# A change to a kernel

A Trainium2 kernel in raw Bass. Each change is traced through the code before it is run; then its result is given, and at the end why.

## The inputs

From the reference program:

~~~python
D_MODEL = 2048
BATCH = 1
SEQ = 256
DEPTH = 1
N_MIXERS = 2
EPS = 1e-6
ML_HEADS = 8
ML_DQK = 128
ML_DV = 256
ML_CHUNK = 64
GATE_CAP = 15.0
SW_HEADS = 32
SW_KV_HEADS = 4
SW_HEAD_DIM = 64
SW_WINDOW = 128
SW_BLOCK = 128
D_FF = 5632
CONV_WIDTH = 3
kernel_name = "hybrid_mlstm_swa_convffn_adaln"
_drawn_inputs = setup_inputs
def setup_inputs(seed: int = 0) -> dict:
    key = jax.random.key(seed)
    ks = jax.random.split(key, 24)
    D, F = D_MODEL, D_FF
    H = ML_HEADS
    ml_in = 2 * H * ML_DQK + 2 * H * ML_DV + 2 * H
    sw_in = (SW_HEADS + 2 * SW_KV_HEADS) * SW_HEAD_DIM
    def nrm(k, shape, scale):
        return jax.random.normal(k, shape, jnp.float32) * scale
    f_bias = jnp.linspace(3.0, 6.0, H, dtype=jnp.float32)
    gate_bias = jnp.concatenate([nrm(ks[4], (H,), 0.1), f_bias + nrm(ks[5], (H,), 0.1)])
    return {
        "x": nrm(ks[0], (BATCH, SEQ, D), 1.0),
        "c": nrm(ks[1], (BATCH, D), 1.0),
        "l0_w_mod": nrm(ks[2], (D, 6 * D), 0.5 * D ** -0.5),
        "l0_b_mod": nrm(ks[3], (6 * D,), 0.01),
        "l0_w_in": nrm(ks[6], (D, ml_in), D ** -0.5),
        "l0_gate_bias": gate_bias,
        "l0_h_norm": 1.0 + nrm(ks[7], (H * ML_DV,), 0.02),
        "l0_w_out": nrm(ks[8], (H * ML_DV, D), (H * ML_DV) ** -0.5),
        "l0_w_up": nrm(ks[9], (D, 2 * F), D ** -0.5),
        "l0_conv_w": nrm(ks[10], (CONV_WIDTH, 2 * F), CONV_WIDTH ** -0.5),
        "l0_conv_b": nrm(ks[11], (2 * F,), 0.01),
        "l0_w_down": nrm(ks[12], (F, D), F ** -0.5),
        "l1_w_mod": nrm(ks[13], (D, 6 * D), 0.5 * D ** -0.5),
        "l1_b_mod": nrm(ks[14], (6 * D,), 0.01),
        "l1_w_qkv": nrm(ks[15], (D, sw_in), D ** -0.5),
        "l1_q_norm": 1.0 + nrm(ks[16], (SW_HEAD_DIM,), 0.02),
        "l1_k_norm": 1.0 + nrm(ks[17], (SW_HEAD_DIM,), 0.02),
        "l1_sinks": nrm(ks[18], (SW_HEADS,), 1.0),
        "l1_w_out": nrm(ks[19], (SW_HEADS * SW_HEAD_DIM, D), (SW_HEADS * SW_HEAD_DIM) ** -0.5),
        "l1_w_up": nrm(ks[20], (D, 2 * F), D ** -0.5),
        "l1_conv_w": nrm(ks[21], (CONV_WIDTH, 2 * F), CONV_WIDTH ** -0.5),
        "l1_conv_b": nrm(ks[22], (2 * F,), 0.01),
        "l1_w_down": nrm(ks[23], (F, D), F ** -0.5),
    }
def setup_inputs(seed=0):
    import zlib
    import numpy as np
    out = dict(_drawn_inputs(seed))
    spreads = {}
    factors = {'l0_b_mod': 4.938, 'l0_h_norm': 78.974, 'l0_conv_b': 87.613}
    for name, (base, spread) in spreads.items():
        noise = np.random.default_rng([zlib.crc32(name.encode()), seed]).standard_normal(out[name].shape)
        drawn = base * np.exp(spread * noise) if base else spread * noise
        out[name] = __import__('jax').numpy.asarray(drawn.astype(out[name].dtype))
    for name, factor in factors.items():
        out[name] = (out[name] * factor).astype(out[name].dtype)
    return out
~~~

## The kernel

This version passes the check below. Parts that the changes do not touch are left out, as marked.

~~~python
import concourse.bass as bass
from concourse import mybir
from contextlib import ExitStack
def hybrid_mlstm_convffn_adaln_kernel(nc, x_d, c_d, w_mod, b_mod, w_in, gate_bias, h_norm, w_out,
                                      w_up, conv_w, conv_b, w_down, out_d):
    f32 = mybir.dt.float32
    f32r = mybir.dt.float32r
    ALU = mybir.AluOpType
    ACT = mybir.ActivationFunctionType
    ds = bass.ds
    P = 128
    SEQ, D = x_d.shape[1], x_d.shape[2]
    TB = SEQ // P
    KT = D // P
    H = gate_bias.shape[0] // 2
    DV = h_norm.shape[0] // H
# ... lines 17 to 21 left out
    QUARTER = 512
# ... lines 23 to 25 left out
    K_FIRST = 6
    PAIRS = (K_FIRST // 2, (KT - K_FIRST) // 2)
    PASS = ([("V", j) for j in range(4)] + [("O", j) for j in range(4)]
# ... lines 29 to 31 left out
    STRIPS = len(PASS[0])
    V_PASS1 = STRIPS * PAIRS[0]
    V_VO = V_PASS1 + 4 * PAIRS[1]
    V_OUT = V_PASS1 + STRIPS * PAIRS[1]
# ... lines 36 to 43 left out
    N_UNITS = u
    F_TILE = [0, 16, 32]
    OUT_ORDER = [(0, 0), (0, 1), (0, 2), (1, 0), (1, 1), (1, 2), (0, 3), (1, 3)] \
# ... lines 47 to 57 stand in the diff
                              36, 38)] \
        + [V_OUT + f for f in (2, 4, 5, 7, 9, 10, 12, 13, 15, 17, 19, 21, 23, 26, 28)]
    assert len(MOD_SLOT) == 3 * KT
# ... lines 61 to 74 left out
    with ExitStack() as ctx:
        def sem(name):
            return ctx.enter_context(nc.semaphore(name))
        KB = 1024
        BASE = (nc.sbuf_base + 63) // 64 * 64
        def place(name, shape, offset, dt=f32):
            return nc.alloc_sbuf_tensor_at(name, shape, dt, offset=BASE + offset)
# ... lines 82 to 84 left out
        m0 = place("m0", [P, 8, 2 * M0_COLS], 0)
# ... lines 86 to 89 left out
        acc = place("acc", [P, 2, D], 80 * KB)
# ... lines 91 to 94 left out
        hm_hi, hm_lo = hm[:, :, 0, :], hm[:, :, 1, :]
        hm_full = place("hm_full", [P, KT, 2, SEQ], 120 * KB)
        xnT = hm_full[:, :, 1, :]
        mod_wide = place("mod_wide", [P, 2, D], 136 * KB)
        o_acc = place("o_acc", [P, H, TB, DV], 152 * KB)
        o_hi = place("o_hi", [P, KT * SEQ], 152 * KB, f32r)
# ... lines 101 to 105 left out
        V_END = 168 * KB + 4 * H * TB * (DV + 1)
# ... lines 107 to 111 left out
        tail = V_END + 16 * KB
# ... lines 113 to 135 left out
        ident = place("ident", [P, P], tail)
        ones = place("ones", [P, P], tail + 512)
        wg = place("wg", [P, 4, 4, 4 * H], tail + 2 * KB, f32r)
        ones_r = place("ones_r", [P, P], tail + KB, f32r)
        g1_hi = place("g1_hi", [P, QUARTER], 116 * KB, f32r)
# ... lines 141 to 146 stand in the diff
        y_tmp = place("y_tmp", [P, TB, QUARTER], tail + 2 * KB)
        cT = place("cT", [P, KT], tail + 6144)
        hnT = place("hnT", [P, KT], tail + 6208)
        cvT = place("cvT", [P, 4 * 2 * FT], tail + 6272)
        scale_p = place("scale_p", [P, KT], tail + 7680)
        shift_p = place("shift_p", [P, KT], tail + 7744)
        small = place("small", [P, 14, TB], tail + 7808)
# ... lines 154 to 156 left out
        ps = ctx.enter_context(nc.psum_tensor("ps", [P, 8, 512], f32))
        m_rows_d = nc.dram_tensor("m_rows", [H, SEQ], f32, kind="Internal").ap()
        c_in, hn_in, cv_in, gb_in = sem("c_in"), sem("hn_in"), sem("cv_in"), sem("gb_in")
        sp_began = sem("sp_began")
# ... lines 161 to 168 stand in the diff
        half_in = [sem(f"half_in{s}") for s in range(8)]
        raw_in = [sem(f"raw_in{s}") for s in range(4)]
        raw_done = sem("raw_done")
        w_hi_made = sem("w_hi_made")
# ... lines 173 to 180 left out
        colsum_done = sem("colsum_done")
        silu_c = sem("silu_c")
        params_T = sem("params_T")
        params_made = sem("params_made")
        sc_made = sem("sc_made")
# ... lines 186 to 192 left out
        y_last, z_made, diag_made, rstd_row, t_made = (sem("y_last"), sem("z_made"), sem("diag_made"),
                                                       sem("rstd_row"), sem("t_made"))
        hm_hi_made, hm_scaled, hm_made = sem("hm_hi_made"), sem("hm_scaled"), sem("hm_made")
# ... lines 196 to 225 left out
        RAW0 = 8
        SUM_BANK = (3, 0)
        def m0_adds(i):
            return (1,) if i % 2 == 0 else (0, 1)
        def m0_added(i):
            return sum(len(m0_adds(j)) for j in range(i + 1)), sum(2 - len(m0_adds(j)) for j in range(i + 1))
# ... lines 232 to 246 left out
        def strip_of(vh):
            n = int(vh >= V_PASS1)
            m, kp = divmod(vh - n * V_PASS1, PAIRS[n])
# ... lines 250 to 255 stand in the diff
                buf = v if kind == "V" else o_acc
                return [buf[:, 2 * j:2 * j + 2, t, 0:DV] for t in range(TB)]
            f = (H if kind == "Q" else 0) + 4 * j
            return [kq_rows[:, f:f + 4, t, :] for t in range(TB)]
        def bank_heads(n, m, b):
            heads = 2 if PASS[n][m - n * STRIPS][0] in "VO" else 4
# ... lines 262 to 272 left out
        def b_src(w, row, col):
            return w[ds(row, 4 * P), ds(col, QUARTER)].rearrange("(k p) n -> p k n", p=P)
        block = ctx.enter_context(nc.Block())
        @block.sync
        def _(sp):
            def load(use, src, shape_k, plus=0):
                if use < U_OUT + 3:
                    sp.wait_ge(raw_done, RAW0 + V_OUT - 6 + 2 * (use - U_OUT) + 2)
                else:
                    if use == U_OUT + 3:
                        sp.wait_ge(mod_done, 2 + MOD_WIDE)
                    sp.wait_ge(raw_done, plus * 2 + 2 * use + 2)
                sp.sem_inc(sp_began, 1)
                dst = raw[:, use % 4, :].rearrange("p (k n) -> p k n", k=shape_k)
                sp.dma_start(dst, src).then_inc(raw_in[use % 4], 16)
            def load_mod(m, tile, col, plus=0):
                k = m - MODS_ALONE
                dst, landed, _ = mod_place(k)
                if MOD_WIDE + 2 <= k < MOD_WIDE + 4:
                    sp.wait_ge(half_done, V_OUT)
                elif MOD_WIDE + 4 <= k < 3 * KT:
                    sp.wait_ge(mod_done, k - 1)
                elif k >= MOD_WIDE or k < K_THREE + 2:
                    sp.wait_ge(mod_done, k + 1)
                elif k == K_THREE + 2:
                    sp.wait_ge(raw_done, RAW0 + V_SIX)
                else:
                    sp.wait_ge(mod_done, 2 + k - 3 + 1)
                sp.sem_inc(sp_began, 1)
                sp.dma_start(dst, w_mod[mod_rows(tile), col:col + D]).then_inc(landed, 16)
            def wait_m0(i):
                added, summed = m0_added(i)
                sp.wait_ge(m0_used, added)
                sp.wait_ge(m0_summed, summed)
            def load_m0(i):
# ... lines 308 to 313 stand in the diff
            def load_m1(i):
                n, rows = i // KT, (i % KT) * P
                if i < 3:
                    sp.wait_ge(xn_made, TB)
                elif i < 6:
                    wait_m0((14, 14, 15)[i - 3])
                else:
                    sp.wait_ge(m1_used, i - 5)
                col = MOD_ORDER[n] + M0_COLS
                sp.dma_start(m1[i % 6][:], w_mod[rows:rows + P, col:col + M1_COLS])\
                  .then_inc(m1_in[i % 6], 16)
            def load_half(vh):
                n, m, kp = strip_of(vh)
                kind, j = PASS[n][m - n * STRIPS]
                col = STRIP_COL[kind] + QUARTER * j
                if vh < 8:
                    wait_m0((8, 9, 9, 10, 11, 11, 12, 13)[vh])
                elif vh < V_SIX + 6:
                    sp.wait_ge(raw_done, RAW0 + vh - 8 + 1)
                else:
                    sp.wait_ge(raw_done, RAW0 + vh - 6 + 1)
                sp.dma_start(raw_half(vh)
                             .rearrange("p (k n) -> p k n", k=2),
                             w_in[2 * kp * P:2 * (kp + 1) * P, col:col + QUARTER]
                             .rearrange("(k p) n -> p k n", p=P)).then_inc(half_in[vh % 8], 16)
            def load_due_mods(vh):
                for k in range(3 * KT):
                    if MOD_LOAD[k] == vh:
                        if k < 2:
                            sp.wait_ge(m1_used, 2 * KT)
# ... lines 344 to 347 left out
            sp.dma_start(c_rows[:], c_d[0, :].rearrange("(k p) -> k p", p=P)).then_inc(c_in, 16)
            for t in range(TB):
                sp.dma_start(x[:, t, :], x_d[0, t * P:(t + 1) * P, :]).then_inc(x_in[t], 16)
# ... lines 351 to 360 left out
            for r in range(16):
                load_due_mods(V_OUT + 2 * r)
                load_due_mods(V_OUT + 2 * r + 1)
                if r == 10:
                    sp.wait_ge(hT_ready, H)
                    for t in range(TB):
                        sp.dma_start(x[:, t, :], x_d[0, t * P:(t + 1) * P, :]).then_inc(x_in[t], 16)
# ... lines 368 to 373 left out
            def load_g2(tile, plus=0):
                sp.wait_ge(mod_done, 2 + 3 * KT + tile + plus)
                sp.sem_inc(sp_began, 1)
# ... lines 377 to 385 left out
            for r in range(4):
                sp.wait_ge(raw_done, RAW0 + V_UP + 5 + r)
# ... lines 388 to 403 left out
            with sp.Fori(0, CHUNKS[2] // 2) as i:
# ... lines 405 to 407 left out
            for q in range(4):
                for t in range(TB):
                    sp.wait_ge(x_added, 2 + 2 * (4 + q) + t + 1)
                    sp.dma_start(out_d[0, t * P:(t + 1) * P, q * QUARTER:(q + 1) * QUARTER],
                                 x[:, t, q * QUARTER:(q + 1) * QUARTER]).then_inc(out_stored, 16)
            sp.wait_ge(out_stored, 16 * 4 * TB)
        @block.gpsimd
        def _(pool):
            pool.sem_inc(raw_done, RAW0)
# ... lines 417 to 422 left out
            nc.gpsimd.affine_select(out=ident[:], in_=ident[:], compare_op=ALU.not_equal, fill=1.0,
                                    base=0, pattern=[[-1, P]], channel_multiplier=1)\
                     .then_inc(consts_made, 1)
# ... lines 426 to 431 stand in the diff
                col = MOD_ORDER[n]
                pool.dma_start(acc[0:1, n % 2, :], b_mod[col:col + D].rearrange("(a n) -> a n", a=1))\
                    .then_inc(acc_ready[n % 2], 16)
            pool.wait_ge(sq_made, TB)
            nc.gpsimd.tensor_scalar(ms, ss, 1.0 / D, EPS, ALU.mult, ALU.add).then_inc(ms_made, 1)
            pool.wait_ge(ms_made, 1)
            nc.gpsimd.tensor_tensor(rstd, ms, minus_half, ALU.pow).then_inc(rstd_made, 1)
            pool.wait_ge(colsum_done, 4)
            clear_acc(2)
            pool.wait_ge(colsum_done, 6)
            clear_acc(3)
            pool.wait_ge(consts_made, 4)
            nc.gpsimd.tensor_copy(ones_r[:], ones[:]).then_inc(ones_r_made, 1)
# ... lines 445 to 447 left out
            for n in range(4):
                for j in range(2):
# ... lines 450 to 454 left out
                    nc.gpsimd.tensor_tensor(lo, src, hi.bitcast(f32), ALU.subtract).then_inc(wg_made, 1)
# ... lines 456 to 483 left out
            def add_y(i):
                for t in range(TB):
                    pool.wait_ge(y_scaled, 4 + 2 * i + t + 1)
                    part = x[:, t, ds(i * QUARTER, QUARTER)]
                    nc.gpsimd.tensor_tensor(part, part, y_tmp[:, t, :], ALU.add).then_inc(x_added, 1)
# ... lines 489 to 493 left out
            pool.wait_ge(colsum_done, 10)
# ... lines 495 to 497 left out
            for n, tiles in enumerate(CHUNKS):
                with pool.Fori(0, tiles // 2) as i:
                    for k in range(2):
# ... lines 501 to 504 left out
                        nc.gpsimd.tensor_tensor(act_full[:, k, :], conv_gate[:, k, :],
                                                conv_val[:, k, :], ALU.mult).then_inc(prod_made, 1)
# ... lines 507 to 512 left out
        def _(act):
            def split_hi(v, plus=0):
# ... lines 515 to 520 left out
                nc.scalar.activation(w_hi[:, v % 4, :], raw_half(v), ACT.Copy).then_inc(w_hi_made, 1)
            def first_hi(c):
                act.wait_ge(half_done, V_UP + c - 3)
                if c < 4:
                    act.wait_ge(raw_in[c], 16 * ((V_UP - V_OUT) // 8 + 1))
                nc.scalar.activation(w_hi[:, c % 4, :], raw_half(V_UP + FIRST_HALVES[c]), ACT.Copy)\
                         .then_inc(w_hi_made, 1)
# ... lines 528 to 550 left out
            def modulate_hi(n, first, last):
                for k in range(first, last):
                    nc.scalar.activation(hm_hi[:, k, :], xnT[:, k, :], ACT.Identity,
                                         bias=shift_p[:, k:k + 1], scale=scale_p[:, k:k + 1])\
                             .then_inc(hm_hi_made, 1)
# ... lines 556 to 566 left out
            nc.scalar.activation(cT[:], ps[:, 0, 0:KT], ACT.Copy).then_inc(params_made, 1)
# ... lines 568 to 577 left out
            nc.scalar.activation(hnT[:], ps[:, 1, 0:KT], ACT.Copy).then_inc(params_made, 1)
            act.wait_ge(params_T, 3)
            nc.scalar.activation(cvT[:], ps[:, 2, 0:4 * 2 * FT], ACT.Copy).then_inc(params_made, 1)
            copy_xT0()
            def scale_shift(n, count, src, out, plus_one):
                act.wait_ge(colsum_done, count)
                if plus_one:
                    nc.scalar.activation(out, src, ACT.Copy, bias=1.0).then_inc(sc_made, 1)
                else:
                    nc.scalar.activation(out, src, ACT.Copy).then_inc(sc_made, 1)
# ... lines 588 to 591 left out
            def seed_strip(m):
                if m == STRIPS:
                    act.wait_ge(evac0, 2 * (STRIPS - 1))
                elif m == STRIPS + 1:
                    act.wait_ge(evac0, 2 * STRIPS)
                else:
                    act.wait_ge(evac1, 2 * (m - 1 - STRIPS))
# ... lines 599 to 607 left out
            def gates(e):
# ... lines 609 to 618 left out
                if e == -2:
# ... lines 620 to 623 left out
                    act.wait_ge(consts_made, 4)
# ... lines 625 to 637 left out
            def copy_kqT(s):
# ... lines 639 to 641 left out
                for b in range(2):
                    nc.scalar.activation(kq[:, f + 2 * b:f + 2 * b + 2, :],
                                         ps[:, b, :].rearrange("p (f t) -> p f t", f=2), ACT.Copy)\
# ... lines 645 to 652 stand in the diff
                modulate_hi(0, 2 * g, 2 * g + 2)
                if g == 1:
                    split_hi(2)
            act.wait_ge(xT_copied, KT // 2)
            for p in range(V_PASS1):
                slot_hi(p)
                if p and p % PAIRS[0] == 0:
                    store_strip(p // PAIRS[0] - 1)
                    if p // PAIRS[0] == STRIPS - 1:
                        seed_strip(STRIPS)
                if p == V_PASS1 - 2:
                    scale_shift(0, 4, ps[:, SUM_BANK[0], K_FIRST:KT], scale_p[:, K_FIRST:KT], True)
                    scale_shift(1, 6, ps[:, SUM_BANK[1], K_FIRST:KT], shift_p[:, K_FIRST:KT], False)
                    act.wait_ge(sc_made, 4)
                if p >= V_PASS1 - 2:
                    k = K_FIRST + 2 * (p - (V_PASS1 - 2))
                    modulate_hi(0, k, k + 2)
            for p in range(V_PASS1, V_VO):
                slot_hi(p)
                if p == V_PASS1:
                    store_strip(STRIPS - 1)
                    seed_strip(STRIPS + 1)
                elif (p - V_PASS1) % PAIRS[1] == 0:
                    take_strip(STRIPS + (p - V_PASS1) // PAIRS[1] - 1)
                if p - V_PASS1 in KQ_COPY:
                    copy_kqT(KQ_COPY.index(p - V_PASS1))
                k = K_FIRST + 4 + 2 * (p - V_PASS1)
# ... lines 680 to 747 left out
            def take_z(q):
# ... lines 749 to 751 left out
                for j in range(4):
                    k = 4 * q + j
                    nc.scalar.activation(xnT[:, k, :],
                                         ps[:, 2 + j // 2, (j % 2) * SEQ:(j % 2 + 1) * SEQ],
                                         ACT.Copy, scale=scale_p[:, k:k + 1]).then_inc(z_made, 1)
            for f in range(33):
# ... lines 758 to 761 left out
                else:
                    first_hi(f - 29)
                if f == 32:
                    squares(3, 1)
                    take_z(3)
                    scale_shift(4, 12, ps[:, 1, 0:SUMS_AT[1]], shift_p[:, 0:SUMS_AT[1]], False)
                    act.wait_ge(sc_made, 6)
                if f == 0:
                    take_strip(2 * STRIPS - 1)
                attend(V_OUT + f - V_VO)
                if f == 13:
                    scale_shift(3, 10, ps[:, 1, 0:KT], scale_p[:], True)
                    act.wait_ge(sc_made, 5)
# ... lines 775 to 779 left out
                if f == 18:
                    nc.scalar.preload_act_table_set("silu_and_others")
            for k in range(KT):
# ... lines 783 to 792 stand in the diff
            def take_y(n, q):
                if n:
                    act.wait_ge(y_seeded, 2 * (4 * (n - 1) + q) + 2)
                for t in range(TB):
                    nc.scalar.activation(y_acc[:, t, q * QUARTER:(q + 1) * QUARTER],
                                         ps[:, 2 * (q % 2) + t, :], ACT.Copy).then_inc(y_taken, 1)
            def seed_y(n, q):
# ... lines 800 to 804 left out
                for t in range(TB):
                    nc.scalar.activation(ps[:, 2 * (q % 2) + t, :],
                                         y_acc[:, t, q * QUARTER:(q + 1) * QUARTER], ACT.Copy)\
                             .then_inc(y_seeded, 1)
            for r in range(4):
                act.wait_ge(half_done, V_UP + 5 + r)
# ... lines 811 to 818 left out
                split_hi(V_UP + 8 + r)
# ... lines 820 to 876 left out
        def _(dve):
            def split_lo(v, plus=0):
                if v >= 2 * N_UNITS:
                    return
                dve.wait_ge(w_hi_made, v + 1 + plus)
                nc.vector.tensor_tensor(w_lo[:, v % 4, :], raw_half(v),
                                        w_hi[:, v % 4, :].bitcast(f32), ALU.subtract)\
                         .then_inc(raw_done, 1)
            def first_lo(c):
                dve.wait_ge(w_hi_made, V_UP + c + 1)
                nc.vector.tensor_tensor(w_lo[:, c % 4, :], raw_half(V_UP + FIRST_HALVES[c]),
                                        w_hi[:, c % 4, :].bitcast(f32), ALU.subtract)\
                         .then_inc(raw_done, 1)
            def add_mod(m, tile, plus=0):
# ... lines 891 to 895 left out
                part = acc[:, chunk % 2, :]
                nc.vector.scalar_tensor_tensor(out=part, in0=src,
                                               scalar=cT[:, ds(tile, 1)], in1=part,
                                               op0=ALU.mult, op1=ALU.add).then_inc(mod_done, 1)
# ... lines 900 to 903 left out
            def add_m0(i):
                n, rt = i // 8, 2 * (i % 8)
                if rt == 0:
                    dve.wait_ge(acc_first[n], 16)
# ... lines 908 to 913 stand in the diff
                                                   op0=ALU.mult, op1=ALU.add).then_inc(m0_used, 1)
            def add_m1(i):
                n = i // KT
                dve.wait_ge(m1_in[i % 6], 16 * (i // 6 + 1))
                wait_from_1(dve, m1_used, i)
                part = acc[:, n, M0_COLS:D]
                nc.vector.scalar_tensor_tensor(out=part, in0=m1[i % 6][:],
                                               scalar=cT[:, i % KT:i % KT + 1], in1=part,
                                               op0=ALU.mult, op1=ALU.add).then_inc(m1_used, 1)
            def modulate_lo(n, first, last):
                for k in range(first, last):
                    dve.wait_ge(hm_hi_made, n * KT + k + 1)
                    nc.vector.tensor_scalar(xnT[:, k, :], xnT[:, k, :], scale_p[:, k:k + 1],
                                            shift_p[:, k:k + 1], ALU.mult, ALU.add)\
                             .then_inc(hm_scaled, 1)
                    dve.wait_ge(hm_scaled, n * KT + k + 1)
                    nc.vector.tensor_tensor(hm_lo[:, k, :], xnT[:, k, :],
                                            hm_hi[:, k, :].bitcast(f32), ALU.subtract)\
                             .then_inc(hm_made, 1)
            for n in range(2):
                nc.vector.memset(acc[:, n, :], 0.0).then_inc(acc_cleared, 1)
            nc.vector.memset(gate_b15, 0.0).then_inc(gb_scaled, 1)
            dve.wait_ge(gb_in, 32)
            dve.wait_ge(gb_scaled, 1)
            for rows in (slice(0, H), slice(F_ROW0, G_ROWS)):
# ... lines 939 to 954 stand in the diff
                if 1 <= p <= 2 * KT:
                    add_m1(p - 1)
                if p >= V_PASS1 - 2:
                    if p == V_PASS1 - 2:
                        dve.wait_ge(sc_made, 4)
                    k = K_FIRST + 2 * (p - (V_PASS1 - 2))
                    modulate_lo(0, k, k + 2)
            def gates(e):
                if e == -4:
                    dve.wait_ge(g_low, 1)
                    nc.vector.tensor_tensor(g_sum[:], g_sum[:], ps[0:G_ROWS, 2, SEQ:2 * SEQ], ALU.add)\
                             .then_inc(g_added, 1)
                    dve.wait_ge(g_added, 1)
                    nc.vector.tensor_tensor(g_sum[:], g_sum[:], ps[0:G_ROWS, 2, 0:SEQ], ALU.add)\
                             .then_inc(g_added, 1)
                if e == -1:
                    dve.wait_ge(lf_made, 1)
                    dve.wait_ge(consts_made, 4)
                    nc.vector.tensor_tensor_scan(neg_b[:], ones_row[:], neg_lf[:], 0.0, ALU.mult,
                                                 ALU.add).then_inc(b_made, 1)
                    dve.wait_ge(b_made, 1)
                    nc.vector.scalar_tensor_tensor(out=a_row[:], in0=th[0:H, :], scalar=GATE_CAP,
                                                   in1=neg_b[:], op0=ALU.mult, op1=ALU.add)\
# ... lines 978 to 991 left out
            def attend(e):
                h = head_at(e, E_SCORES + 2)
                if h is not None:
# ... lines 995 to 997 left out
                    nc.vector.scalar_tensor_tensor(out=probs[:], in0=ps[:, 1, 0:SEQ + P],
                                                   scalar=float(DK) ** -0.5, in1=weights[:],
                                                   op0=ALU.mult, op1=ALU.mult).then_inc(probs_made, 1)
# ... lines 1001 to 1021 left out
                if rest == 0 and 0 <= b < 4:
                    dve.wait_ge(g1_hi_made, b + 1)
                    nc.vector.tensor_tensor(g1_lo[:], acc[:, 0, b * QUARTER:(b + 1) * QUARTER],
                                            g1_hi[:].bitcast(f32), ALU.subtract).then_inc(g1_made, 1)
# ... lines 1026 to 1040 left out
            def scale_y(yq, unit_end):
                bank = 4 + 2 * (yq % 2)
# ... lines 1043 to 1049 left out
            def finish(q):
                part = slice(q * QUARTER, (q + 1) * QUARTER)
                dve.wait_ge(g_copied, 8)
                for t in range(TB):
# ... lines 1054 to 1060 left out
                    nc.vector.tensor_tensor(y_tmp[:, t, :], ps[:, 2 * (q % 2) + t, :], g_bc[:, part],
                                            ALU.mult).then_inc(y_scaled, 1)
# ... lines 1063 to 1065 left out
            for f in range(31):
                if f < 29:
                    split_lo(V_OUT + f + 3)
                else:
                    first_lo(f - 29)
# ... lines 1071 to 1075 left out
            last = slice(3 * QUARTER, 4 * QUARTER)
            for t in range(TB):
# ... lines 1078 to 1082 left out
                nc.vector.tensor_tensor(y_tmp[:, t, :], ps[:, 6 + t, :], g_bc[:, last], ALU.mult)\
                         .then_inc(y_scaled, 1)
                dve.wait_ge(y_scaled, 4 + 2 * (3) + t + 1)
                nc.vector.tensor_tensor(x[:, t, last], x[:, t, last], y_tmp[:, t, :], ALU.add)\
                         .then_inc(x_added, 1)
            dve.wait_ge(eps_set, 1)
            dve.wait_ge(sq_made, TB + 4 * TB)
            nc.vector.reduce_sum(ms, ss_quarter[:], mybir.AxisListType.X).then_inc(ss_summed, 1)
            dve.wait_ge(rstd_made, 2)
# ... lines 1092 to 1098 stand in the diff
                         .then_inc(t_made, 1)
            def shift_lo(k):
                if k == SUMS_AT[1]:
                    dve.wait_ge(sc_made, 7)
                dve.wait_ge(hm_hi_made, KT + k + 1)
                nc.vector.scalar_tensor_tensor(out=hm_lo[:, k, :], in0=xnT[:, k, :],
                                               scalar=shift_p[:, k:k + 1], in1=hm_hi[:, k, :].bitcast(f32),
                                               op0=ALU.add, op1=ALU.subtract).then_inc(hm_made, 1)
            dve.wait_ge(rstd_row, 1)
            dve.wait_ge(sc_made, 6)
            for k in range(KT + 2):
                if k < KT:
# ... lines 1111 to 1118 stand in the diff
                dve.wait_ge(acc_ready[1], 16 * 2)
                dve.wait_ge(mod_in[0], 16 * (MOD_USES + WIDE_LOADS + tile + 1) + 16 * plus)
                dve.wait_ge(mod_done, 2 + 3 * KT + tile + plus)
                nc.vector.scalar_tensor_tensor(out=acc[:, 1, :], in0=mod_raw[:, 0, :],
                                               scalar=cT[:, ds(tile + plus, 1)], in1=acc[:, 1, :],
                                               op0=ALU.mult, op1=ALU.add).then_inc(mod_done, 1)
            def take_up(n, r, i):
                w, total = 2 * F_TILE[n] + r, up_sum[:, r % 2, :]
                dve.wait_ge(low_taken, 4 * i + w + 1)
                nc.vector.tensor_tensor(total, ps[:, 4 + r, 0:SEQ], total, ALU.add).then_inc(up_made, 1)
            def convolve(n, r, i):
# ... lines 1130 to 1134 left out
                nc.vector.scalar_tensor_tensor(out=buf[:, 1:SEQ], in0=total[:, 0:SEQ - 1],
                                               scalar=cvT[:, ds(col + 2 * FT, 1)],
                                               in1=buf[:, 1:SEQ], op0=ALU.mult, op1=ALU.add)\
                         .then_inc(tap1_made, 1)
                dve.wait_ge(tap1_made, 4 * i + w + 1)
                nc.vector.scalar_tensor_tensor(out=buf[:, 2:SEQ], in0=total[:, 0:SEQ - 2],
                                               scalar=cvT[:, ds(col, 1)],
                                               in1=buf[:, 2:SEQ], op0=ALU.mult, op1=ALU.add)\
# ... lines 1143 to 1181 left out
        def _(pe):
            mm = nc.tensor.matmul
# ... lines 1184 to 1192 left out
            def up_unit(u, w, plus=0):
# ... lines 1194 to 1196 left out
                pe.wait_ge(raw_done, RAW0 + v + 1 + plus)
# ... lines 1198 to 1202 left out
                pe.wait_ge(raw_done, RAW0 + v + 2 + plus)
# ... lines 1204 to 1208 left out
            def b_half(u, half, banks, group, groups, act_hi3, act_lo3, clear=True):
                v = 2 * u + half
                pe.wait_ge(raw_done, RAW0 + v + 1)
                for j in range(2):
# ... lines 1213 to 1216 left out
                    for t in range(TB):
# ... lines 1218 to 1220 left out
                        mm(out, s_hi, hi, start=first, stop=False, skip_group_check=True)
                        mm(out, s_hi, lo, start=False, stop=False, skip_group_check=True)
                        last = mm(out, s_lo, hi, start=False, stop=final, skip_group_check=True)
                last.then_inc(half_done, 1)
            def last_unit(u, banks, k0, act_hi3, act_lo3):
                pe.wait_ge(raw_done, RAW0 + 2 * u + 2)
                for t in range(TB):
                    out = ps[:, banks + t, :]
                    for j in range(4):
                        v, c0 = 2 * u + j // 2, (j % 2) * QUARTER
                        hi, lo = w_hi[:, v % 4, c0:c0 + QUARTER], w_lo[:, v % 4, c0:c0 + QUARTER]
                        s_hi = act_hi3[:, k0 + j, t * P:(t + 1) * P]
                        s_lo = act_lo3[:, k0 + j, t * P:(t + 1) * P]
                        mm(out, s_hi, hi, start=False, stop=False, skip_group_check=True)
                        mm(out, s_hi, lo, start=False, stop=False, skip_group_check=True)
                        last = mm(out, s_lo, hi, start=False, stop=(j == 3), skip_group_check=True)
# ... lines 1237 to 1240 left out
            def in_half(vh):
                n, m, kp = strip_of(vh)
                bank = strip_banks(m)
                first, final = (0, 2 * PAIRS[0] - 1) if n == 0 else (2 * PAIRS[0], KT - 1)
                if 2 * kp == first and m >= 2:
                    if n == 0:
# ... lines 1247 to 1257 stand in the diff
                        out = ps[:, bank + t, :]
                        s_hi = hm_hi[:, k, t * P:(t + 1) * P]
                        s_lo = hm_lo[:, k, t * P:(t + 1) * P]
                        mm(out, s_hi, hi, start=(k == 0), stop=False, skip_group_check=True)
                        mm(out, s_hi, lo, start=False, stop=False, skip_group_check=True)
                        last = mm(out, s_lo, hi, start=False, stop=(k == final),
                                  skip_group_check=True)
# ... lines 1265 to 1276 left out
            def column_sums(n, bank, first, last_k, start=True):
                for k in range(first, last_k):
                    last = mm(ps[:, bank, k:k + 1], acc[:, n % 2, k * P:(k + 1) * P],
                              ones[:, 0:1], start=start, stop=True, skip_group_check=not start)
                last.then_inc(colsum_done, 1)
            def wide_sums(n, bank, at, first, last_k):
                for k in range(first, last_k):
# ... lines 1284 to 1291 stand in the diff
                        for t in range(TB):
                            k = 2 * g + j
                            last = nc.tensor.transpose(
                                ps[:, 4 + g % 4, j * SEQ + t * P:j * SEQ + (t + 1) * P],
                                xn0[:, t, k * P:(k + 1) * P], ident[:])
                    last.then_inc(xT_ready, 1)
# ... lines 1298 to 1303 stand in the diff
            for j in range(4):
                last = nc.tensor.transpose(ps[:, 2, j * 2 * FT:(j + 1) * 2 * FT], cv_rows[:, j, :],
                                           ident[0:2 * FT, 0:2 * FT])
            last.then_inc(params_T, 1)
            def sum_m0(i):
# ... lines 1309 to 1327 stand in the diff
                    pe.wait_ge(hm_made, KT)
                    pe.wait_ge(params_made, 3)
                for k in range(k0, k0 + 2):
                    c0 = k // 4 * 4 * F_ROW0 + k % 4 * H
                    both = hm[:, k, :, :].rearrange("p a t -> p (a t)")
                    last = mm(ps[0:2 * F_ROW0 + G_ROWS, 2, :],
# ... lines 1334 to 1338 left out
            for p in range(V_PASS1):
                in_half(p)
                for n, at in ((0, 24), (1, V_PASS1 - 3)):
                    if p == at:
                        pe.wait_ge(m1_used, KT * (n + 1))
                        pe.wait_ge(sc_made, 2)
                        column_sums(n, SUM_BANK[n], K_FIRST, K_FIRST + 5)
                    elif p == at + 1:
                        column_sums(n, SUM_BANK[n], K_FIRST + 5, KT)
            for p in range(V_PASS1, V_VO):
                in_half(p)
                if p - V_PASS1 in KQ_TURN:
                    if p - V_PASS1 == KQ_TURN[0]:
                        pe.wait_ge(sc_made, 4)
# ... lines 1353 to 1355 left out
            def attend(e):
                if e == 2:
                    pe.wait_ge(em_made, 1)
                    pe.wait_ge(a_made, 1)
                    pe.wait_ge(sc_made, 4)
# ... lines 1361 to 1391 left out
                if rest == 0 and 0 <= b < 4:
# ... lines 1393 to 1396 left out
                    mm(ps[:, 1, :], ones_r[:], g1_lo[:], start=False, stop=True).then_inc(g_summed, 1)
# ... lines 1398 to 1414 left out
            def transpose_quarter(q):
                pe.wait_ge(x_added, 2 + 2 * q + 2)
                if q:
                    pe.wait_ge(z_made, 4 * q)
# ... lines 1419 to 1427 left out
            for r in range(16):
                q, g = OUT_ORDER[r]
                if g == 0:
                    if q < 2:
                        pe.wait_ge(evac1, 2 * (STRIPS - 1 + q))
# ... lines 1433 to 1438 left out
                for half in range(2):
# ... lines 1440 to 1443 left out
                    if 4 <= r < 6:
# ... lines 1445 to 1448 left out
                        column_sums(3, 1, k, k + 4)
            pe.wait_ge(mod_done, 2 + 3 * KT)
            pe.wait_ge(sc_made, 5)
            wide_sums(4, 1, 0, 0, SUMS_AT[0])
            transpose_quarter(3)
            wide_sums(4, 1, SUMS_AT[0], *SUMS_AT)
            pe.wait_ge(diag_made, 2)
            pe.wait_ge(o_made, 2 * H)
# ... lines 1457 to 1467 stand in the diff
                    if k == 0:
                        pe.wait_ge(hm_hi_made, KT + 1)
                        for part in range(2):
                            if part == 1:
                                pe.wait_ge(hm_made, KT + 1)
                            for r in range(2):
                                mm(ps[:, 4 + r, part * SEQ:(part + 1) * SEQ], w_hi[:, r, 0:P],
                                   hm[:, 0, part, :], start=(part == 0), stop=False,
                                   skip_group_check=True)
# ... lines 1477 to 1479 left out
                    pe.wait_ge(hm_made, KT + k + 1)
                    for r in range(2):
                        up_hi(r, c + r, k)
                    for r in range(2):
                        last = up_lo(r, c + r, k, stop=(k == KT - 1))
# ... lines 1485 to 1493 stand in the diff
            act_hi3 = act_hi[:].rearrange("p (k t) -> p k t", k=16)
# ... lines 1495 to 1500 stand in the diff
            unit_half(7, 3, KT // 2)
            pe.wait_ge(up_made, 1)
            for n, tiles in enumerate(CHUNKS):
# ... lines 1504 to 1507 left out
                for r in range(tiles):
# ... lines 1509 to 1521 left out
                    if n == 2 and r == 0:
# ... lines 1523 to 1525 left out
                        for b in range(4):
                            part = slice(b * QUARTER, (b + 1) * QUARTER)
# ... lines 1528 to 1549 left out
~~~

## The check

Each version is built for the chip and then run in the instruction-level simulator with its race detector on. The run must end, and the outputs must be finite and agree with the reference within bounds. A version can fail by a data race, a semaphore race, a deadlock, NaN or inf, wrong values, a read of memory that it has not written, or a refusal by the build. The simulator fills memory that was never written with NaN and refuses most reads of bytes that still belong to an earlier tile. The race detector takes semaphore waits and drains, with what follows from them, as order. Queue order serves between TensorE's matmuls and transposes, except in the row-tile case below; on another engine it does not order a compute instruction's write after an earlier compute instruction's read, whatever the distance. It also counts as data races, when nothing orders them, two engines on one PSUM bank and 32-partition quadrant, reads included; two matmuls from different row tiles of one tiling mode into one bank and quadrant; and two Pool instructions in which different Q7 cores both read or both write the same 16 partitions, the cores being counted from each operand's start partition. A wait on an engine's compute instruction covers its earlier compute instructions. Most reads of SBUF or PSUM bytes last written under another tensor's name are refused, padding included.

## Change 1, to the kernel above

~~~diff
--- before.py
+++ after.py
@@ -47,11 +47,12 @@
         + [(q, g) for q in (2, 3) for g in range(4)]
     PAIR0 = F_TILE
     V_UP = 2 * U_UP[0]
-    SUMS_AT = (7, 13)
+    SUMS_AT = (7, 11)
     FIRST_HALVES = [2 * r for r in range(4)] + [2 * r + 1 for r in range(4)]
     C_SH1, C_SC1, C_G1, C_SH2, C_SC2, C_G2 = (D * n for n in range(6))
     MOD_ORDER = [C_SC1, C_SH1, C_G1, C_SC2, C_SH2, C_G2]
     M0_COLS, M1_COLS = K_FIRST * P, (KT - K_FIRST) * P
+    WIDE = 64
     MODS_ALONE = 2 * KT
     MOD_SLOT = [V_PASS1 + p for p in (5, 7, 8, 10, 12, 13, 15, 17, 18)] \
         + [V_VO + e for e in (0, 1, 3, 4, 6, 8, 9, 11, 13, 14, 16, 18, 19, 21, 23, 24, 26, 28, 29, 31, 33, 34,
@@ -141,6 +142,9 @@
         g1_lo = place("g1_lo", [P, QUARTER], 118 * KB, f32r)
         g2_hi = place("g2_hi", [P, D], 32 * KB, f32r)
         g2_lo = place("g2_lo", [P, D], 40 * KB, f32r)
+        hm_first = place("hm_first", [P, 2, SEQ], tail + 2 * KB)
+        still = place("still", [P, 2 * P], tail + KB)
+        c_wide = place("c_wide", [P, KT // 4, WIDE], V_END)
         wg_raw = place("wg_raw", [P, KT, 2 * H], tail + 5 * KB)
         m_row = place("m_row", [H, SEQ], tail + 5 * KB)
         ones_row = place("ones_row", [H, SEQ], tail + 4 * KB)
@@ -161,8 +165,10 @@
         x_in = [sem(f"x_in{t}") for t in range(TB)]
         wg_in = sem("wg_in")
         consts_made = sem("consts_made")
+        still_made, c_wide_made = sem("still_made"), sem("c_wide_made")
         pool_step = sem("pool_step")
         m0_in = [sem(f"m0_in{s}") for s in range(8)]
+        m0_last = sem("m0_last")
         m0_used, m0_summed = sem("m0_used"), sem("m0_summed")
         m1_in = [sem(f"m1_in{s}") for s in range(6)]
         m1_used = sem("m1_used")
@@ -250,6 +256,8 @@
             return n, n * STRIPS + m, n * PAIRS[0] + kp
         def strip_banks(m):
             return 4 + 2 * (m % 2)
+        def first_sums(n):
+            return ps[:, SUM_BANK[n], :].rearrange("p (k c) -> p k c", c=WIDE)[:, 0:K_FIRST, 0]
         def strip_sums(n, m):
             kind, j = PASS[n][m - n * STRIPS]
             if kind in "VO":
@@ -308,6 +316,13 @@
                 n, rows = i // 8, 2 * (i % 8) * P
                 if i >= 8:
                     wait_m0(i - 8)
+                if i == 15:
+                    for j in range(2):
+                        sp.dma_start(m0[:, i % 8, j * M0_COLS:(j + 1) * M0_COLS],
+                                     w_mod[rows + j * P:rows + (j + 1) * P,
+                                           MOD_ORDER[n]:MOD_ORDER[n] + M0_COLS])\
+                          .then_inc(m0_last if j else m0_in[i % 8], 16)
+                    return
                 sp.dma_start(m0[:, i % 8, :].rearrange("p (j n) -> p j n", j=2),
                              w_mod[rows:rows + 2 * P, MOD_ORDER[n]:MOD_ORDER[n] + M0_COLS]
                              .rearrange("(j p) n -> p j n", p=P)).then_inc(m0_in[i % 8], 16)
@@ -426,6 +441,7 @@
             nc.gpsimd.memset(ones[:], 1.0).then_inc(consts_made, 1)
             nc.gpsimd.memset(ones_row[:], 1.0).then_inc(consts_made, 1)
             nc.gpsimd.memset(minus_half, -0.5).then_inc(consts_made, 1)
+            nc.gpsimd.memset(still[:], 1.0).then_inc(still_made, 1)
             def clear_acc(n):
                 nc.gpsimd.memset(acc[:, n % 2, :], 0.0).then_inc(acc_cleared, 1)
                 pool.wait_ge(acc_cleared, n + 1)
@@ -645,8 +661,8 @@
                              .then_inc(kqT_copied, 1)
             split_hi(0)
             split_hi(1)
-            scale_shift(0, 1, ps[:, SUM_BANK[0], 0:K_FIRST], scale_p[:, 0:K_FIRST], True)
-            scale_shift(1, 2, ps[:, SUM_BANK[1], 0:K_FIRST], shift_p[:, 0:K_FIRST], False)
+            scale_shift(0, 1, first_sums(0), scale_p[:, 0:K_FIRST], True)
+            scale_shift(1, 2, first_sums(1), shift_p[:, 0:K_FIRST], False)
             act.wait_ge(sc_made, 2)
             act.wait_ge(xT_copied, K_FIRST // 2)
             for g in range(K_FIRST // 2):
@@ -783,10 +799,10 @@
                 act.wait_ge(t_made, k + 1)
                 nc.scalar.activation(hm_hi[:, k, :], xnT[:, k, :], ACT.Identity,
                                      bias=shift_p[:, k:k + 1]).then_inc(hm_hi_made, 1)
-                if k in (9, 10):
-                    first_hi(k - 5)
-                if k == 8:
-                    scale_shift(4, 13, ps[:, 2, 0:KT - SUMS_AT[1]], shift_p[:, SUMS_AT[1]:KT], False)
+                if k in (8, 9):
+                    first_hi(k - 4)
+                if k == 7:
+                    scale_shift(4, 13, ps[:, 7, 0:KT - SUMS_AT[1]], shift_p[:, SUMS_AT[1]:KT], False)
                     act.wait_ge(sc_made, 7)
             first_hi(6)
             first_hi(7)
@@ -908,6 +924,8 @@
                 dve.wait_ge(m0_in[i % 8], 16 * (n + 1))
                 part = acc[:, n, 0:M0_COLS]
                 for j in m0_adds(i):
+                    if i == 15 and j == 1:
+                        dve.wait_ge(m0_last, 16)
                     wait_from_1(dve, m0_used, m0_added(i - 1)[0] + m0_adds(i).index(j))
                     nc.vector.scalar_tensor_tensor(out=part, in0=m0[:, i % 8, j * M0_COLS:(j + 1) * M0_COLS],
                                                    scalar=cT[:, rt + j:rt + j + 1], in1=part,
@@ -939,16 +957,27 @@
                 nc.vector.tensor_scalar(gate_b15[rows, :], gate_b[rows, :], 1.0 / GATE_CAP, None, ALU.mult)\
                          .then_inc(gb_scaled, 1)
             dve.wait_ge(params_made, 1)
+            dve.wait_ge(consts_made, 4)
+            for j in range(KT // 4):
+                nc.vector.tensor_scalar(c_wide[:, j, :], ones[:, 0:WIDE], cT[:, 4 * j:4 * j + 1], None,
+                                        ALU.mult).then_inc(c_wide_made, 1)
             for i in range(16):
                 add_m0(i)
             split_lo(0)
-            split_lo(1)
             dve.wait_ge(sc_made, 2)
             dve.wait_ge(xT_copied, K_FIRST // 2)
-            for g in range(K_FIRST // 2):
-                modulate_lo(0, 2 * g, 2 * g + 2)
-                if g == 1:
-                    split_lo(2)
+            for k in range(2):
+                nc.vector.tensor_scalar(hm_first[:, k, :], xnT[:, k, :], scale_p[:, k:k + 1],
+                                        shift_p[:, k:k + 1], ALU.mult, ALU.add).then_inc(hm_scaled, 1)
+                dve.wait_ge(hm_scaled, k + 1)
+                dve.wait_ge(hm_hi_made, k + 1)
+                nc.vector.tensor_tensor(hm_lo[:, k, :], hm_first[:, k, :], hm_hi[:, k, :].bitcast(f32),
+                                        ALU.subtract).then_inc(hm_made, 1)
+            modulate_lo(0, 2, 3)
+            split_lo(1)
+            modulate_lo(0, 3, 4)
+            split_lo(2)
+            modulate_lo(0, 4, K_FIRST)
             dve.wait_ge(xT_copied, KT // 2)
             for p in range(V_PASS1):
                 split_lo(p + 3)
@@ -1092,7 +1121,6 @@
             for t in range(TB):
                 nc.vector.tensor_scalar(rstd_diag[:, t, :], ident[:], rstd[:, t:t + 1], None, ALU.mult)\
                          .then_inc(diag_made, 1)
-            first_lo(2)
             def normalise(k):
                 dve.wait_ge(z_made, k + 1)
                 nc.vector.tensor_tensor(xnT[:, k, :], xnT[:, k, :], ps[:, 0, 0:SEQ], ALU.mult)\
@@ -1111,8 +1139,9 @@
                     normalise(k)
                 if k >= 2:
                     shift_lo(k - 2)
-                if k in (4, 10, 11):
-                    first_lo({4: 3, 10: 4, 11: 5}[k])
+                if k == KT // 2 + 1:
+                    for c in range(2, 6):
+                        first_lo(c)
             first_lo(6)
             first_lo(7)
             def add_g2(tile, plus):
@@ -1247,11 +1276,11 @@
                         pe.wait_ge(evac0, 2 * (m - 1))
                     else:
                         pe.wait_ge(seeded, 2 * (m - STRIPS + 1))
-                if m % STRIPS == 0:
-                    pe.wait_ge(hm_made, 2 * kp + 2)
                 pe.wait_ge(raw_done, RAW0 + vh + 1)
                 for i in range(2):
                     k = 2 * kp + i
+                    if m % STRIPS == 0:
+                        pe.wait_ge(hm_made, k + 1)
                     hi = w_hi[:, vh % 4, i * QUARTER:(i + 1) * QUARTER]
                     lo = w_lo[:, vh % 4, i * QUARTER:(i + 1) * QUARTER]
                     for t in range(TB):
@@ -1284,8 +1313,12 @@
                     last = mm(ps[:, bank, at + k - first:at + k - first + P],
                               acc[:, n % 2, k * P:(k + 1) * P], ones[:], start=True, stop=True)
                 last.then_inc(colsum_done, 1)
+            def keep_clock(n, bank):
+                for _ in range(n):
+                    mm(ps[:, bank, 0:2 * P], still[:, 0:P], still[:], start=True, stop=True)
             def transpose_x0():
                 pe.wait_ge(xn_made, TB)
+                pe.wait_ge(params_made, 3)
                 for g in range(KT // 2):
                     wait_from_1(pe, xT_copied, g - 3)
                     for j in range(2):
@@ -1298,6 +1331,8 @@
             pe.wait_ge(consts_made, 4)
             pe.wait_ge(silu_c, 1)
             nc.tensor.transpose(ps[:, 0, 0:KT], c_rows[:], ident[0:KT, 0:KT]).then_inc(params_T, 1)
+            pe.wait_ge(still_made, 1)
+            keep_clock(9, 7)
             pe.wait_ge(hn_in, 16)
             nc.tensor.transpose(ps[:, 1, 0:KT], hn_rows[:], ident[0:KT, 0:KT]).then_inc(params_T, 1)
             pe.wait_ge(cv_in, 32)
@@ -1309,19 +1344,29 @@
                 n, rt = i // 8, 2 * (i % 8)
                 pe.wait_ge(m0_in[i % 8], 16 * (n + 1))
                 for k in range(K_FIRST):
-                    last = mm(ps[:, SUM_BANK[n], k:k + 1], m0[:, i % 8, k * P:(k + 1) * P],
-                              cT[:, rt:rt + 1], start=(rt == 0 and k == 0), stop=False,
+                    last = mm(ps[:, SUM_BANK[n], k * WIDE:(k + 1) * WIDE], m0[:, i % 8, k * P:(k + 1) * P],
+                              c_wide[:, rt // 4, :], start=(rt == 0 and k == 0), stop=False,
                               skip_group_check=True)
                 last.then_inc(m0_summed, 1)
-            pe.wait_ge(params_made, 1)
+            def add_first_sums(n):
+                pe.wait_ge(m0_used, m0_added(8 * n + 7)[0])
+                for k in range(K_FIRST):
+                    last = mm(ps[:, SUM_BANK[n], k * WIDE:(k + 1) * WIDE],
+                              acc[:, n % 2, k * P:(k + 1) * P], ones[:, 0:WIDE], start=False, stop=True,
+                              skip_group_check=True)
+                last.then_inc(colsum_done, 1)
+            pe.wait_ge(c_wide_made, KT // 4)
             sum_m0(0)
+            keep_clock(1, 7)
             sum_m0(2)
             transpose_x0()
             for n in range(2):
                 for i in range(8 * n + (0 if n else 4), 8 * n + 8, 2):
                     sum_m0(i)
-                pe.wait_ge(m0_used, m0_added(8 * n + 7)[0])
-                column_sums(n, SUM_BANK[n], 0, K_FIRST, start=False)
+                    if i > 8:
+                        keep_clock(2 if i == 14 else 1, 2)
+                add_first_sums(n)
+            keep_clock(1, 2)
             def gate_sums(k0):
                 if k0 == 0:
                     pe.wait_ge(wg_made, 8)
@@ -1457,11 +1502,9 @@
             for t in range(TB):
                 last = mm(ps[:, 0, t * P:(t + 1) * P], ones[:], rstd_diag[:, t, :], start=True, stop=True)
             last.then_inc(rstd_row, 1)
-            pe.wait_ge(z_made, KT)
-            wide_sums(4, 2, 0, SUMS_AT[1], KT)
-            for _ in range(3):
-                mm(ps[:, 5, :], o_hi[:, 0:P], o_hi[:, 0:QUARTER], start=True, stop=True)
             pe.wait_ge(y_scaled, 4 + 8)
+            wide_sums(4, 7, 0, SUMS_AT[1], KT)
+            mm(ps[:, 6, :], o_hi[:, 0:P], o_hi[:, 0:QUARTER], start=True, stop=True)
             def two_units(c, k0):
                 pe.wait_ge(raw_done, RAW0 + V_UP + c + 2)
                 for k in range(k0, k0 + KT // 2):
@@ -1485,9 +1528,10 @@
                         if k == k0 + KT // 2 - 1:
                             last.then_inc(half_done, 1)
             def unit_half(c, r, k0):
-                pe.wait_ge(raw_done, RAW0 + V_UP + c + 1)
+                pe.wait_ge(w_hi_made, V_UP + c + 1)
                 for k in range(k0, k0 + KT // 2):
                     up_hi(r, c, k)
+                pe.wait_ge(raw_done, RAW0 + V_UP + c + 1)
                 for k in range(k0, k0 + KT // 2):
                     last = up_lo(r, c, k, stop=(k == KT - 1))
                 last.then_inc(half_done, 1)
@@ -1495,6 +1539,7 @@
             act_lo3 = act_lo[:].rearrange("p (k t) -> p k t", k=16)
             two_units(0, 0)
             unit_half(2, 2, 0)
+            pe.wait_ge(sc_made, 7)
             unit_half(3, 3, 0)
             two_units(4, KT // 2)
             unit_half(6, 2, KT // 2)
~~~

### Trace

1. Hunks in order.
   - `SUMS_AT` 13 to 11; `WIDE = 64`.
   - New `hm_first` (tail+2 KB, 2 KiB), `still` (tail+KB, 1 KiB), `c_wide` (V_END, 1 KiB).
   - Semaphores `still_made`, `c_wide_made`, `m0_last`; helper `first_sums`.
   - `load_m0(15)` split into two DMAs.
   - Pool memset of `still`.
   - ACT reads `first_sums`; `first_hi(4)`, `first_hi(5)` and the second shift read move, now from bank 7.
   - DVE: second wait in `add_m0(15)`, `c_wide` made, first six tiles reordered, `first_lo(2..5)` moved to k = 9.
   - PE: per-k `hm_made` wait, `keep_clock`, 64-wide sums, `wide_sums` into bank 7, `unit_half` waits first on `w_hi_made`, new `sc_made` 7 wait.

2. The wide sums. PE sums even i only, so rt = 0, 4, 8, 12 and `c_wide[:, rt // 4, :]` takes j = 0..3, made from `cT[:, 4*j]`: the right columns. Outputs are k*64 for k = 0..5, ending at column 384 of 512. `start` is true for i = 0 (bank 3) and i = 8 (bank 0) at k = 0 only. The Trainium skill's PSUM page says this clears the bits of the whole bank, so k = 1..5 overwrite first and then add. `add_first_sums` adds the `acc` half with ones. `first_sums` picks columns 0, 64, ..., 320, shape [128, 6]. Values agree.

3. Is `c_wide` made from finished inputs? DVE waits `params_made` 1 for `cT` and `consts_made` 4 for `ones`: the identity, `ones`, `ones_row` and `minus_half` increments total 4. PE waits `c_wide_made` 4, and there are four writes. Closed.

4. Load 15. Use 1 of slot 7 gives `m0_in[7]` 16 more, so DVE's wait for 32 covers half 0; half 1 waits `m0_last` 16. `m0_adds(15)` is (0, 1), so PE never reads this slot's load 15. The `wait_m0(7)` guard precedes both DMAs.

5. `still` and `ones_r`. They share 512 bytes at tail+KB. Pool writes `ones_r` after `colsum_done` 6; the last `keep_clock(1, 2)` is issued before the column sums that raise it past 2. A wait on a PE instruction covers earlier ones, so reads of `still` are over. PE waits `still_made` before its first read.

6. `keep_clock` banks. Bank 7 is written before `transpose_x0`, whose ACT copies come later. Bank 2 held the `cvT` source; could PE hit it while ACT reads? The new `pe.wait_ge(params_made, 3)` inside `transpose_x0` precedes every bank 2 call. Bank 0 for i = 8 is also covered by it, as `cT` was copied out.

7. `hm_first` at tail+2 KB shares bytes with `wg`. DVE reads it for `hm_lo` 0 and 1, raising `hm_made` to 2. PE waits that in `in_half(0)`, and Pool writes `wg` after `colsum_done` 6, from p = 34. Ordered. `hm_lo[k]` overlays `xnT[k]`: the write waits `hm_scaled` k+1 (own read done) and `hm_hi_made` k+1 (ACT read done). `modulate_lo(0, 2, 3)` then expects `hm_scaled` 3, and gets 2+1.

8. DVE order is now lo 0, tiles 0, 1, 2, lo 1, tile 3, lo 2, tiles 4, 5. PE at p = 0 needs `raw_done` RAW0+1 and `hm_made` 1 then 2; p = 1 needs RAW0+2, 3, then 4; p = 2 needs RAW0+3, 5 and 6. In pass two, m = STRIPS takes k = 6..15 with `hm_made` k+1. No DVE step there waits on PE's product, so no cycle. ACT's order is unchanged.

9. Second half, `SUMS_AT`. Sums 0..6 and 7..10 go to bank 1, read by `ps[:, 1, 0:11]`; the overlapping 128-wide writes run upward, leaving each first column. The remaining five go to bank 7. Was bank 7 free? `finish` of the last quarter reads `ps[:, 6 + t, :]`, and `y_scaled` 12 is its last increment; the PE wait now stands before `wide_sums`. Both banks are free. The next bank 7 writer is `unit_half(3, 3, 0)`, preceded by `pe.wait_ge(sc_made, 7)`, so ACT's read is over.

10. The removed `z_made` KT wait guarded bank 2; nothing printed writes banks 2 and 3 before `hm_made` KT+1, and the sums now use bank 7.

11. Can the moved splits deadlock? DVE at k = 9 has done `normalise(9)` and `shift_lo(7)`. ACT can do tile 8 and `first_hi(4)`, needing `half_done` V_UP+1, then tile 9 and `first_hi(5)`, needing V_UP+2. PE's `two_units(0, 0)` ends at tile 7, needs `hm_made` KT+8, and increments once per r, giving both. Its weights 0 and 1 were split in the f loop. ACT at k = 7 waits `colsum_done` 13, which PE reaches earlier. `first_lo(2..5)` then proceed. `shift_lo(11)` waits `sc_made` 7, already raised. No cycle.

12. Slot reuse: `first_lo(4)` rewrites `w_lo[0]` after `w_hi_made` V_UP+5, which follows ACT's wait on unit 0's `half_done`. `unit_half` reads `w_hi` after `w_hi_made` V_UP+c+1 and `w_lo` after `raw_done`. Closed.

13. `c_wide` at V_END: the other tensors between V_END and tail are in left-out lines. Were a weight slot there, `split_lo(0)` would precede any wait on `sum_m0(14)`. The printed lines cannot settle this; it remains the main doubt.

14. Forecast: every count and PSUM handover printed closes. The riskiest new access is the bank 7 sum read by ACT, closed by `pe.wait_ge(y_scaled, 4 + 8)` before and `pe.wait_ge(sc_made, 7)` after. A pass is expected, with residual risk of a race through the unseen neighbours of `c_wide`.

Verdict before the run: it passes the check (chance of passing: 70 in 100).

### Result

The version passed the check. It also gave the right result on a Trainium2 chip.

## Why change 1 passed

A near version deadlocked:

~~~text
DeadlockException: Deadlock detected!
simulate(): machine quiescent with 25 timeline(s) still parked — deadlock:
  core 0 I-2080: parked on SemWait { wait: SyncWait { sync_type: semaphore, id: 176, ant_name: Some("t_made"), wait_mode: sem_ge_imm, wait_value: Some(11), wait_reg: None }, receive_overhead_ns: 8 }
  core 0 I-3763: parked on SemWait { wait: SyncWait { sync_type: semaphore, id: 143, ant_name: Some("w_hi_made"), wait_mode: sem_ge_imm, wait_value: Some(134), wait_reg: None }, receive_overhead_ns: 7 }
[cut]
~~~

From that version to this one:

~~~diff
--- before.py
+++ after.py
@@ -800,7 +800,7 @@
                 nc.scalar.activation(hm_hi[:, k, :], xnT[:, k, :], ACT.Identity,
                                      bias=shift_p[:, k:k + 1]).then_inc(hm_hi_made, 1)
-                if k in (9, 10):
-                    first_hi(k - 5)
-                if k == 8:
+                if k in (8, 9):
+                    first_hi(k - 4)
+                if k == 7:
                     scale_shift(4, 13, ps[:, 7, 0:KT - SUMS_AT[1]], shift_p[:, SUMS_AT[1]:KT], False)
                     act.wait_ge(sc_made, 7)
~~~

The easiest place to break is the ring between ACT and DVE in the second normalisation. DVE now runs `first_lo(2)` to `first_lo(5)` together at `if k == KT // 2 + 1:`, that is k = 9, after `normalise(9)` and `shift_lo(7)`. `first_lo(5)` waits for `w_hi_made` V_UP+6. ACT gives that increment in `first_hi(5)`, which `if k in (8, 9):` with `first_hi(k - 4)` puts after tile 9. Tile 9 needs `t_made` 10, and `normalise(9)` has already raised it.

The near version kept `if k in (9, 10):` with `first_hi(k - 5)`, so `first_hi(5)` stood behind tile 10. Its message fits: `t_made` awaited at 11 is ACT at tile 10, and `w_hi_made` awaited at 134 is `first_lo(5)`, since V_UP is 128. `normalise(10)`, the source of the eleventh `t_made`, stood behind that same `first_lo(5)` on DVE. The message names the two waits; their engines follow from the code.

ACT's other needs are met: `first_hi(5)` waits for `half_done` V_UP+2, and `two_units(0, 0)` needs `hm_made` no higher than KT+8, given by `shift_lo(7)`, and `raw_done` RAW0+V_UP+2, given by `first_lo(1)` in the f loop. The deciding rule comes from the code: an engine issues its waits in order, so no increment may stand behind a wait that depends on it.

The trace in hindsight. The forecast was right. Step 11 decided it: it walked tile 8, `first_hi(4)`, tile 9, `first_hi(5)` and the two `half_done` values, although it did not state that `first_hi(5)` needs only `t_made` 10. Step 8 is false in "No DVE step there waits on PE's product": DVE waits `sc_made` 4, which ACT raises after `colsum_done` 6 from PE; PE gives that after `in_half(34)`, so no cycle follows. Step 9 is false in "`finish` of the last quarter reads `ps[:, 6 + t, :]`": the separate `last` loop reads it, while `finish` reads `ps[:, 2 * (q % 2) + t, :]`. Step 13 rested on left-out lines around V_END; the pass settles that doubt for the simulator's checks.

To carry over. When several splits on one engine are gathered at one loop trip, check that the last partner value they wait for is produced by the other engine before it needs anything from this engine's next trip.
